# A change to a kernel

A Trainium2 kernel in Tile. Each change is traced through the code before it is run; then its result is given, and at the end why.

## The reference

~~~python
import math
import jax, jax.numpy as jnp
from jax import lax
import numpy as np
D_MODEL = 1024
BATCH = 1
SEQ = 512
DEPTH = 1
CHUNK = 64
LEFT_CHUNKS = 8
BAND = LEFT_CHUNKS + 1
N_HEADS = 16
HEAD_DIM = 64
D_ATTN = N_HEADS * HEAD_DIM
MAX_REL = 128
D_RNN = D_MODEL
N_RG_BLOCKS = 16
RG_BLOCK = D_RNN // N_RG_BLOCKS
CONV_W = 4
RG_C = 8.0
D_FF = ((8 * D_MODEL // 3 + 255) // 256) * 256
IN_COLS = 3 * D_ATTN + 2 * D_RNN + 2 * D_MODEL
EPS = 1e-6
NEG_INF = -1e30
kernel_name = "hybrid_chunked_attn_rglru_gated_block"
def rmsnorm(x, g):
    xf = x.astype(jnp.float32)
    var = jnp.mean(xf * xf, axis=-1, keepdims=True)
    return (xf * lax.rsqrt(var + EPS) * g.astype(jnp.float32)).astype(x.dtype)
def rel_bias_band(table):
    i = jnp.arange(CHUNK)[:, None]
    m = jnp.arange(BAND * CHUNK)[None, :]
    dist = i - m + LEFT_CHUNKS * CHUNK
    idx = jnp.clip(dist, -MAX_REL, MAX_REL) + MAX_REL
    return table[:, idx]
def chunked_band_attention(q, k, v, rel_table):
    B, S, _ = q.shape
    nc = S // CHUNK
    q = q.reshape(B, nc, CHUNK, N_HEADS, HEAD_DIM)
    k = k.reshape(B, nc, CHUNK, N_HEADS, HEAD_DIM)
    v = v.reshape(B, nc, CHUNK, N_HEADS, HEAD_DIM)
    pad = jnp.zeros((B, LEFT_CHUNKS, CHUNK, N_HEADS, HEAD_DIM), k.dtype)
    kp = jnp.concatenate([pad, k], axis=1)
    vp = jnp.concatenate([pad, v], axis=1)
    kb = jnp.concatenate([kp[:, j:j + nc] for j in range(BAND)], axis=2)
    vb = jnp.concatenate([vp[:, j:j + nc] for j in range(BAND)], axis=2)
    scale = 1.0 / math.sqrt(HEAD_DIM)
    s = jnp.einsum('bnqhd,bnkhd->bhnqk', q, kb).astype(jnp.float32) * scale
    s = s + rel_bias_band(rel_table).astype(jnp.float32)[None, :, None, :, :]
    key_chunk = jnp.arange(nc)[:, None] - LEFT_CHUNKS + (jnp.arange(BAND * CHUNK)[None, :] // CHUNK)
    valid = key_chunk >= 0
    s = jnp.where(valid[None, None, :, None, :], s, NEG_INF)
    p = jax.nn.softmax(s, axis=-1).astype(v.dtype)
    o = jnp.einsum('bhnqk,bnkhd->bnqhd', p, vb)
    return o.reshape(B, S, D_ATTN)
def causal_depthwise_conv(x, w, b):
    S = x.shape[1]
    xp = jnp.pad(x, ((0, 0), (CONV_W - 1, 0), (0, 0)))
    y = sum(xp[:, j:j + S] * w[j] for j in range(CONV_W))
    return y + b
def rg_lru(x, w_r, b_r, w_i, b_i, lam):
    B, S, D = x.shape
    xb = x.reshape(B, S, N_RG_BLOCKS, RG_BLOCK)
    r = jax.nn.sigmoid(jnp.einsum('bsnd,nde->bsne', xb, w_r).reshape(B, S, D) + b_r)
    i = jax.nn.sigmoid(jnp.einsum('bsnd,nde->bsne', xb, w_i).reshape(B, S, D) + b_i)
    log_a = -RG_C * r.astype(jnp.float32) * jax.nn.softplus(-lam.astype(jnp.float32))
    a = jnp.exp(log_a)
    mult = jnp.sqrt(-jnp.expm1(2.0 * log_a))
    bx = mult * (i * x).astype(jnp.float32)
    def combine(left, right):
        a1, b1 = left
        a2, b2 = right
        return a1 * a2, a2 * b1 + b2
    _, h = lax.associative_scan(combine, (a, bx), axis=1)
    return h.astype(x.dtype)
def setup_inputs(seed: int = 0) -> dict:
    key = jax.random.key(seed)
    ks = jax.random.split(key, 20)
    L = DEPTH
    def nrm(k, shape, fan_in):
        return jax.random.normal(k, shape, jnp.float32) * (fan_in ** -0.5)
    x = jax.random.normal(ks[0], (BATCH, SEQ, D_MODEL), jnp.float32)
    norm_mix_g = 1.0 + 0.05 * jax.random.normal(ks[1], (L, D_MODEL), jnp.float32)
    w_in = nrm(ks[2], (L, D_MODEL, IN_COLS), D_MODEL)
    b_merge = 0.01 * jax.random.normal(ks[3], (L, 2 * D_MODEL), jnp.float32)
    rel_table = 0.5 * jax.random.normal(ks[4], (L, N_HEADS, 2 * MAX_REL + 1), jnp.float32)
    w_attn_out = nrm(ks[5], (L, D_ATTN, D_MODEL), D_ATTN)
    conv_w = nrm(ks[6], (L, CONV_W, D_RNN), CONV_W)
    conv_b = 0.01 * jax.random.normal(ks[7], (L, D_RNN), jnp.float32)
    w_rg_r = nrm(ks[8], (L, N_RG_BLOCKS, RG_BLOCK, RG_BLOCK), RG_BLOCK)
    b_rg_r = 0.01 * jax.random.normal(ks[9], (L, D_RNN), jnp.float32)
    w_rg_i = nrm(ks[10], (L, N_RG_BLOCKS, RG_BLOCK, RG_BLOCK), RG_BLOCK)
    b_rg_i = 0.01 * jax.random.normal(ks[11], (L, D_RNN), jnp.float32)
    u = jax.random.uniform(ks[12], (L, D_RNN), jnp.float32, 0.9, 0.999)
    a0 = u ** (1.0 / RG_C)
    rg_lambda = jnp.log(a0) - jnp.log1p(-a0)
    w_rnn_out = nrm(ks[13], (L, D_RNN, D_MODEL), D_RNN)
    w_o = nrm(ks[14], (L, D_MODEL, D_MODEL), D_MODEL)
    norm_ffn_g = 1.0 + 0.05 * jax.random.normal(ks[15], (L, D_MODEL), jnp.float32)
    w_ffn_in = nrm(ks[16], (L, D_MODEL, 2 * D_FF), D_MODEL)
    w_ffn_out = nrm(ks[17], (L, D_FF, D_MODEL), D_FF)
    final_norm_g = 1.0 + 0.05 * jax.random.normal(ks[18], (D_MODEL,), jnp.float32)
    return {"x": x, "norm_mix_g": norm_mix_g, "w_in": w_in, "b_merge": b_merge,
            "rel_table": rel_table, "w_attn_out": w_attn_out, "conv_w": conv_w,
            "conv_b": conv_b, "w_rg_r": w_rg_r, "b_rg_r": b_rg_r, "w_rg_i": w_rg_i,
            "b_rg_i": b_rg_i, "rg_lambda": rg_lambda, "w_rnn_out": w_rnn_out, "w_o": w_o,
            "norm_ffn_g": norm_ffn_g, "w_ffn_in": w_ffn_in, "w_ffn_out": w_ffn_out,
            "final_norm_g": final_norm_g}
def reference(x, norm_mix_g, w_in, b_merge, rel_table, w_attn_out, conv_w, conv_b,
              w_rg_r, b_rg_r, w_rg_i, b_rg_i, rg_lambda, w_rnn_out, w_o,
              norm_ffn_g, w_ffn_in, w_ffn_out, final_norm_g):
    h = x
    splits = [D_ATTN, 2 * D_ATTN, 3 * D_ATTN, 3 * D_ATTN + D_RNN,
              3 * D_ATTN + 2 * D_RNN, 3 * D_ATTN + 2 * D_RNN + D_MODEL]
    for l in range(DEPTH):
        xn = rmsnorm(h, norm_mix_g[l])
        u = jnp.einsum('bsd,de->bse', xn, w_in[l])
        q, k, v, xr, gr, ga, gb = jnp.split(u, splits, axis=-1)
        ya = chunked_band_attention(q, k, v, rel_table[l]) @ w_attn_out[l]
        xc = causal_depthwise_conv(xr, conv_w[l], conv_b[l])
        hr = rg_lru(xc, w_rg_r[l], b_rg_r[l], w_rg_i[l], b_rg_i[l], rg_lambda[l])
        yb = (hr * jax.nn.gelu(gr)) @ w_rnn_out[l]
        gates = jax.nn.sigmoid(jnp.concatenate([ga, gb], axis=-1) + b_merge[l])
        g_a, g_b = jnp.split(gates, 2, axis=-1)
        h = h + (g_a * ya + g_b * yb) @ w_o[l]
        hn = rmsnorm(h, norm_ffn_g[l])
        gu = hn @ w_ffn_in[l]
        g, up = jnp.split(gu, 2, axis=-1)
        h = h + (jax.nn.silu(g) * up) @ w_ffn_out[l]
    return rmsnorm(h, final_norm_g)
_drawn_inputs = setup_inputs
def setup_inputs(seed=0):
    import zlib
    import numpy as np
    out = dict(_drawn_inputs(seed))
    spreads = {}
    factors = {'norm_mix_g': 2.9,
     'b_merge': 25.827,
     'conv_b': 3.199,
     'b_rg_r': 38.212,
     'b_rg_i': 34.542,
     'norm_ffn_g': 4.39}
    for name, (base, spread) in spreads.items():
        noise = np.random.default_rng([zlib.crc32(name.encode()), seed]).standard_normal(out[name].shape)
        drawn = base * np.exp(spread * noise) if base else spread * noise
        out[name] = __import__('jax').numpy.asarray(drawn.astype(out[name].dtype))
    for name, factor in factors.items():
        out[name] = (out[name] * factor).astype(out[name].dtype)
    return out
~~~

## The kernel

This version passes the check below. Parts that the changes do not touch are left out, as marked.

~~~python
from contextlib import ExitStack
import concourse.bass as bass
import concourse.tile as tile
from concourse import mybir
from concourse._compat import with_exitstack
from concourse.masks import make_identity
F32 = mybir.dt.float32
F32R = mybir.dt.float32r
AF = mybir.ActivationFunctionType
ALU = mybir.AluOpType
PSUM = bass.MemoryType.PSUM
P = 128
D = 1024
S = 512
KT = D // P
NT = S // P
HEADS = 16
HD = 64
DFF = 2816
FT = DFF // P
MAXREL = 128
EPS = 1e-6
NEG = -1e30
GELU_C = 0.7978845608028654
GELU_A = 0.044715
C_Q, C_K, C_V, C_XR, C_GR, C_GA, C_GB = (i * D for i in range(7))
V_CW, V_CB, V_BR, V_BI, V_LAM, V_BM, V_GF = 0, 32, 40, 48, 56, 64, 80
NV = 88
CW = 256
@with_exitstack
def block_kernel(ctx: ExitStack, tc: tile.TileContext, x, norm_mix_g, w_in, b_merge, rel_table,
# ... lines 32 to 35 left out
    def pool_of(name, bufs=1, side="left"):
        return tc.tile_pool(name=name, bufs=bufs, side=side, reuse_waits="tile")
    def opened(name, bufs=1, side="left"):
        st = ExitStack()
        return st, st.enter_context(pool_of(name, bufs, side))
    cp = ctx.enter_context(pool_of("cp"))
    wp = ctx.enter_context(pool_of("wp", 2))
    tg_ = ctx.enter_context(pool_of("tg", 2))
    xn_stack, xnp = opened("xnT")
    nm_stack, nm = opened("norm")
    rnn_stack, rnp = opened("rnn", 1, "right")
    qk_stack, qkp = opened("qk", 3, "right")
    rw_stack, rw = opened("rw", 2, "right")
    rw2_stack, rw2 = opened("rw2", 2, "right")
    ps = ctx.enter_context(tc.tile_pool(name="ps", bufs=2, space=PSUM))
    dr = ctx.enter_context(tc.tile_pool(name="dr", bufs=1, space=bass.MemoryType.DRAM))
    def f(ap):
        return ap.bitcast(F32)
    def mm_tile(name, tag="mm"):
        return ps.tile([P, S], F32, tag=tag, bufs=4 if tag == "mm" else 2, name=name)
    def mm3(o, sh, sl, mh, ml, start, stop):
        pe.matmul(o, sh, mh, start=start, stop=False)
        pe.matmul(o, sh, ml, start=False, stop=False)
        pe.matmul(o, sl, mh, start=False, stop=stop)
    def split(hi, lo, src):
        act.activation(hi, src, AF.Copy)
        dve.tensor_sub(lo, src, f(hi))
    def split_pair(o, src):
        split(o[:, 0], o[:, 1], src)
    def cols(src, col, width=CW):
        return (src, col, width)
    chunks = []
    index = {}
    strassen = [f"gb{j}" for j in range(2, KT, 2)] + [f"yb{j}" for j in range(0, KT, 2)]
    strassen += [f"f{w}{j}" for j in range(2, FT, 2) for w in "gu"]
    def plan(name, *parts, rows=0, kts=KT):
        index[name] = len(chunks)
        chunks.append((name, parts, rows, kts))
    for j in range(0, KT, 2):
        plan(f"xr{j}", cols(w_in, C_XR + j * P))
        plan(f"gr{j}", cols(w_in, C_GR + j * P))
    def plan_qk(pr):
        plan(f"qk{pr}", cols(w_in, C_Q + pr * P, P), cols(w_in, C_K + pr * P, P))
    def plan_v(gr):
        plan(f"v{gr}", cols(w_in, C_V + gr * CW))
    plan_qk(0)
    for j in range(0, KT, 2):
        plan(f"gb{j}", cols(w_in, C_GB + j * P))
    for j in range(0, KT, 2):
        plan(f"yb{j}", cols(w_rnn_out, j * P))
    plan_v(0)
    for pr in range(1, HEADS // 2):
        plan_qk(pr)
        if pr in (2, 4, 6):
            plan_v(pr // 2)
    for j in range(0, KT, 2):
        plan(f"ga{j}", cols(w_in, C_GA + j * P))
    for j in range(0, KT, 2):
        plan(f"ya{j}", cols(w_attn_out, j * P))
    for cc in (0, 2, 3, 1):
        plan(f"wo{cc}", cols(w_o, cc * CW))
    for j in range(0, FT, 2):
        plan(f"fg{j}", cols(w_ffn_in, j * P))
        plan(f"fu{j}", cols(w_ffn_in, DFF + j * P))
    for cc in range(4):
        for k0 in range(0, FT, KT):
            plan(f"fo{cc}_{k0}", cols(w_ffn_out, cc * CW), rows=k0 * P, kts=min(KT, FT - k0))
    made = []
    whole = slice(0, CW)
    raws = {}
    extra = {}
    def load(name, k):
        _, parts, rows, kts = chunks[index[name]]
        n = min(4, kts - k)
        at = rows + k * P
        pl, bufs = wp, 3
        if name in strassen and name[0] == "f":
            loads[0] += 1
            pl, bufs = (room[0], 1) if loads[0] % 4 == 0 else (wp, 3)
        raw = pl.tile([P, n, CW], F32, tag="raw", bufs=bufs, name=f"raw_{name}_{k}")
        to = 0
        for src, col, width in parts:
            sp.dma_start(out=raw[:, :, to:to + width],
                         in_=src[at:at + n * P, col:col + width].rearrange("(k p) e -> p k e", p=P))
            to += width
        raws[name, k] = raw
# ... lines 122 to 124 left out
    def weight_sums(name):
# ... lines 126 to 128 left out
        r0, r1 = raws.pop((name, 0)), raws.pop((name, 4))
        a11, a21, a12, a22 = r0[:, :, 0:P], r0[:, :, P:CW], r1[:, :, 0:P], r1[:, :, P:CW]
        sc = room[0]
        s21, s34 = (pl.tile([P, 2, 4, P], F32, tag=tag, bufs=1, name=f"{tag}_{name}")
                    for pl, tag in ((tp if name[1] == "b" else sc, "s21"), (sc, "s34")))
        s2, s1, s3, s4 = s21[:, 0], s21[:, 1], s34[:, 0], s34[:, 1]
        dve.tensor_add(s1, a21, a22)
        dve.tensor_sub(s2, s1, a11)
        other = pool if name in ("fg2", "fu2", "fg4") else dve
        other.tensor_sub(s3, a11, a21)
        other.tensor_sub(s4, a12, s2)
        blocks_ = {}
        for group in ((("a11", a11), ("a12", a12)), (("s2", s2), ("s1", s1)), (("s3", s3), ("s4", s4)), (("a22", a22),)):
            pl, tag, bufs = sc, "a22", 1 if name[1] == "b" else 2
            if len(group) == 2:
                slots[0] += name[0] == "f"
                pl, tag, bufs = (sc, "whl", 1) if name[0] == "f" and slots[0] % 5 == 0 else (wp, "whl", 4)
            o = pl.tile([P, len(group), 2, 4, P], F32R, tag=tag, bufs=bufs, name=f"whl_{name}_{group[0][0]}")
            together = group[0][0] in ("s2", "s3") and name != "fg2"
            if together:
                split(o[:, :, 0], o[:, :, 1], (s21 if group[0][0] == "s2" else s34)[:])
            for i, (key, src) in enumerate(group):
                if not together:
                    split(o[:, i, 0], o[:, i, 1], src)
                blocks_[key] = o[:, i]
        return blocks_
    def prefetch(n):
        while len(made) < min(n, len(chunks), index.get(barrier[0], len(chunks))):
            name, parts, rows, kts = chunks[len(made)]
            if name in strassen:
                made.append(weight_sums(name))
                continue
            tiles = []
            for k in range(0, kts, 4):
                n_ = min(4, kts - k)
                if name in extra:
                    hl = extra[name].tile([P, 2, n_, CW], F32R, tag="whl", bufs=4, name=f"whl_{name}_{k}")
                else:
                    hl = wp.tile([P, 2, n_, CW], F32R, tag="whl", bufs=4, name=f"whl_{name}_{k}")
                if (name, k) not in raws:
                    load(name, k)
                raw = raws.pop((name, k))
                if len(made) == 0 and k:
                    act.activation(hl[:, 0], raw[:], AF.Copy)
                    pool.tensor_sub(hl[:, 1], raw[:], f(hl[:, 0]))
                else:
                    split(hl[:, 0], hl[:, 1], raw[:])
                tiles.append(hl)
            made.append(lambda part, k, at, tiles=tiles: tiles[k // 4][:, part, k % 4, at])
    def weights(name, ahead=1):
        prefetch(index[name] + 1 + ahead)
        return made[index[name]]
    def project(o, whl, c, xs, lo=0, hi=S):
        n = len(xs)
        for k in range(n):
            at = slice(c * P, (c + 1) * P)
            mm3(o[:, lo:hi], whl(0, k, at), whl(1, k, at),
                xs[k][:, 0, lo:hi], xs[k][:, 1, lo:hi], k == 0, k == n - 1)
    def block_sums(eng, blk, t, done):
        for i, kh, half, less in ((0, 0, 1, (0, 0)), (1, 1, 1, 0), (3, 1, 0, 1), (2, 1, 1, (0, 1))):
            def terms():
                yield eng.tensor_sub, blk(kh, half, 0), None if less in (0, 1) else blk(*less, 0)
                yield eng.tensor_add, None, blk(kh, half, 1)
                if less not in (0, 1):
                    yield eng.tensor_sub, None, blk(*less, 1)
            for op, one, two in terms():
                n = len(one or two)
                for m in range(n):
                    at = slice(4 // n * m, 4 // n * (m + 1))
                    o = t[i][:, at]
                    op(o, f(one[m]) if one else o, f(two[m]) if two else t[less][:, at])
                    yield
            done(i)
            yield
    def right_side(blk_at, sums):
        out = {f"b{kh + 1}{half + 1}": lambda part, k, kh=kh, half=half: blk_at(kh, half, part, k)
               for kh in range(2) for half in range(2)}
        out.update({f"t{i + 1}": lambda part, k, i=i: sums[i][:, part, k] for i in range(4)})
        return out
    def product(o, w, b, start):
        for k in range(4):
            for i, (wi, bi) in enumerate(((0, 0), (0, 1), (1, 0))):
                pe.matmul(o, w[:, wi, k], b(bi, k), start=start and k == 0 and i == 0,
                          stop=k == 3 and i == 2, skip_group_check=True)
    def block_product(name, i, right, c):
        w = weights(name)
        p = ps.tile([P, 256], F32, tag="mm", bufs=4, name=f"p_{name}")
        q = ps.tile([P, 2, 256], F32, tag="st"[i % 2], bufs=2, name=f"q_{name}")
        a, b = (tg_.tile([P, 2, 256], F32, tag="tg", name=f"keep{n}_{name}") for n in "ab")
        def keep(o, src):
            act.activation(o, src, AF.Copy)
        product(p[:], w["a11"], right["b11"], True)
        keep(a[:, 0], p[:])
        product(q[:, 0], w["a12"], right["b21"], True)
        product(p[:], w["s2"], right["t2"], False)
        keep(a[:, 1], p[:])
        product(q[:, 1], w["s1"], right["t1"], True)
        keep(b[:, 0], q[:, 1])
        product(p[:], w["s3"], right["t3"], False)
        keep(b[:, 1], p[:])
        product(q[:, 1], w["s4"], right["b22"], False)
        dve.tensor_add(c[:, 3], b[:, 0], b[:, 1])
        dve.tensor_add(c[:, 0:2], q[:], a[:])
        product(p[:], w["a22"], right["t4"], False)
        keep(c[:, 2], p[:])
    xt = [nm.tile([P, D], F32, name=f"x{t}") for t in range(NT)]
    for t in range(2):
        sp.dma_start(out=xt[t][:], in_=x[t * P:(t + 1) * P, :])
    idle = tg_.tile([P, S], mybir.dt.bfloat16, tag="tg", name="idle")
    dve.memset(idle[:], 0.0)
    busy = ps.tile([P, S], F32, tag="mm", bufs=4, name="busy")
    for _ in range(16):
        pe.matmul(busy[:], idle[:, 0:P], idle[:], start=True, stop=True)
    gm_r = nm.tile([8, P], F32, name="gm_r")
    act.dma_start(out=gm_r[:], in_=norm_mix_g.rearrange("(t p) -> t p", p=P))
    ident = cp.tile([P, P], F32, name="ident")
    make_identity(nc, ident[:])
    eps_t = cp.tile([P, 1], F32, name="eps_t")
    dve.memset(eps_t[:], EPS)
    warm = cp.tile([P, 1], F32, name="warm")
# ... lines 249 to 255 left out
    for name, w in (("r", w_rg_r), ("i", w_rg_i)):
        raw = nm.tile([P, 8, P], F32, name=f"wrg_raw_{name}")
# ... lines 258 to 262 left out
    vr = nm.tile([NV, P], F32, name="vr")
    sp.dma_start(out=vr[V_CW:V_CW + 32, :], in_=conv_w.rearrange("w (t p) -> (w t) p", p=P))
    for at, vec, n in ((V_CB, conv_b, 8), (V_BR, b_rg_r, 8), (V_BI, b_rg_i, 8), (V_LAM, rg_lambda, 8), (V_BM, b_merge, 16),
                       (V_GF, norm_ffn_g, 8)):
        sp.dma_start(out=vr[at:at + n, :], in_=vec.rearrange("(t p) -> t p", p=P))
    tab = nm.tile([HEADS, 2 * MAXREL + 1], F32, name="tab")
    act.dma_start(out=tab[:], in_=rel_table)
    def rstd(ssq, name):
        sd = cp.tile([P, 1], F32, tag="sd", bufs=4, name=f"sd_{name}")
        act.activation(sd[:], ssq, AF.Sqrt, bias=eps_t[:], scale=1.0 / D)
        rs = cp.tile([P, 1], F32, tag="rs", bufs=4, name=f"rs_{name}")
        dve.reciprocal(rs[:], sd[:])
        return rs
    def norm_half(pl, src, ssq, g, dst, half, name, whole_of=None, then=None):
        xs = []
        for i in range(2):
            t = 2 * half + i
            rs = rstd(ssq[t], f"{name}{t}")
            xsc = pl.tile([P, D], F32, tag="xs", bufs=2, name=f"xs_{name}{t}")
# ... lines 282 to 285 left out
        for jp in range(0, KT, 2):
            pt = ps.tile([P, 2, 256], F32, tag="t", bufs=2, name=f"pt_{name}{half}_{jp}")
# ... lines 288 to 297 left out
    def features(pl, tag, name):
        t = pl.tile([P, KT, 2, S], F32R, tag=tag, name=name)
        return t, [t[:, k] for k in range(KT)]
    ssq = []
    def squares(t):
        junk = nm.tile([P, D], F32, tag="junk", bufs=1, name=f"junk{t}")
        q = cp.tile([P, 1], F32, tag="ssq", bufs=4, name=f"ssq{t}")
        act.activation(junk[:], xt[t][:], AF.Square, accum_out=q[:])
        ssq.append(q[:])
    gm_p = ps.tile([P, S], F32, tag="s", bufs=2, name="gm_p")
    pe.transpose(gm_p[:, 0:8], gm_r[:], ident[0:8, 0:8])
    gm = cp.tile([P, 8], F32, name="gm")
    act.copy(gm[:], gm_p[:, 0:8])
    xn_whole, xnT = features(xnp, "xn", "xnT")
    def xn_at(k, part, half):
        return xnT[k][:, part, half * 256:half * 256 + 256]
# ... lines 314 to 317 left out
    def first_half(name):
        whl = weights(name, 0)
        for c in range(2):
            first[name, c] = mm_tile(f"po_{name}_{c}")
            project(first[name, c], whl, c, xnT, 0, 256)
# ... lines 323 to 327 left out
    vp = ps.tile([P, S], F32, tag="t", bufs=2, name="vp")
    pe.transpose(vp[:, 0:NV], vr[:], ident[0:NV, 0:NV])
    vc = cp.tile([P, NV], F32, name="vc")
    dve.tensor_copy(vc[:], vp[:, 0:NV])
    hb = cp.tile([P, 32], F32, name="hb")
# ... lines 333 to 335 left out
    ext = nm.tile([HEADS, 640], F32, tag="junk", bufs=1, name="ext")
    ext_d = dr.tile([HEADS, 640], F32, name="ext_d")
# ... lines 338 to 340 left out
    def bias_tile(h):
        b = aw.tile([P, S], F32, tag="bias", bufs=2, name=f"bias{h}")
        src = ext_d[h:h + 1, 0:S]
        band = bass.AP(tensor=src.tensor, offset=src.offset, ap=[[1, P], [1, S]])
        sp.dma_start(out=b[:], in_=band)
        pool.memset(b[64:128, 448:512], NEG)
        return b
    def softplus_neg():
        lam = vc[:, V_LAM:V_LAM + 8]
        al = cp.tile([P, 8], F32, name="sp_al")
        act.activation(al[:], lam, AF.Abs)
        e = cp.tile([P, 8], F32, name="sp_e")
        act.activation(e[:], al[:], AF.Exp, scale=-1.0)
        e2 = cp.tile([P, 8], F32, name="sp_e2")
        dve.tensor_scalar(e2[:], e[:], 2.0, None, ALU.add)
        r = cp.tile([P, 8], F32, name="sp_r")
        dve.reciprocal(r[:], e2[:])
        s = cp.tile([P, 8], F32, name="sp_s")
        dve.tensor_mul(s[:], e[:], r[:])
        s2 = cp.tile([P, 8], F32, name="sp_s2")
        dve.tensor_mul(s2[:], s[:], s[:])
        poly = cp.tile([P, 8], F32, name="sp_p")
# ... lines 363 to 369 left out
        neg = cp.tile([P, 8], F32, name="sp_n")
        dve.tensor_scalar(neg[:], lam, -1.0, 0.0, ALU.mult, ALU.max)
        dve.scalar_tensor_tensor(neg[:], poly[:], 2.0, neg[:], ALU.mult, ALU.add)
        sp2 = cp.tile([P, 8], F32, name="sp2")
        dve.tensor_scalar(sp2[:], neg[:], 2.0, None, ALU.mult)
        sp4 = cp.tile([P, 8], F32, name="spm4")
# ... lines 376 to 379 left out
    for name, raw in zip("ri", wrg_raw):
        hl = rw2.tile([P, 2, 8, P], F32R, bufs=1, name=f"wrg_{name}")
# ... lines 382 to 385 left out
    t_stack, tp = opened("sums", 4)
    xn_sums = [None] * 4
    xn_tmp = tp.tile([P, 4, 256], F32, tag="tmp", bufs=1, name="xn_tmp")
    def xn_block(kh, half, part):
        return [xn_whole[:, k:k + 2, part, half * 256:half * 256 + 256] for k in (4 * kh, 4 * kh + 2)]
    def xn_sum(i):
        o = xn_sums[i] = tp.tile([P, 2, 4, 256], F32R, tag="sum", name=f"xn_sum{i}")
        act.activation(o[:, 0], xn_tmp[:], AF.Copy)
        for k in (0, 2):
            pool.tensor_sub(o[:, 1, k:k + 2], xn_tmp[:, k:k + 2], f(o[:, 0, k:k + 2]))
    xn_steps = block_sums(pool, xn_block, [xn_tmp] * 4, xn_sum)
    xn_right = right_side(lambda kh, half, part, k: xn_at(4 * kh + k, part, half), xn_sums)
    u_pairs = []
    def rnn_conv(j, po_xr):
        def tap(w):
            return vc[:, V_CW + 8 * w + j:V_CW + 8 * w + j + 1]
        xc = rw.tile([P, S], F32, tag="xc", name=f"xc{j}")
        act.activation(xc[:], po_xr[:], AF.Identity, bias=vc[:, V_CB + j:V_CB + j + 1], scale=tap(3))
        for d in range(1, 4):
            dve.scalar_tensor_tensor(xc[:, d:S], po_xr[:, 0:S - d], tap(3 - d), xc[:, d:S], ALU.mult, ALU.add)
        xch = rw2.tile([P, 2, S], F32R, tag="xch", name=f"xch{j}")
        act.activation(xch[:, 0], xc[:], AF.Copy)
        pool.tensor_sub(xch[:, 1], xc[:], f(xch[:, 0]))
        return xc, xch
    def rnn_gelu(j, po_gr):
        g = rw.tile([P, S], F32, tag="g", name=f"g{j}")
        act.activation(g[:], po_gr[:], AF.Square, scale=(GELU_C * GELU_A) ** 0.5)
        dve.scalar_tensor_tensor(g[:], g[:], GELU_C, po_gr[:], ALU.add, ALU.mult)
        act.activation(g[:], g[:], AF.Tanh)
        dve.scalar_tensor_tensor(g[:], g[:], 1.0, po_gr[:], ALU.add, ALU.mult)
        return g
    def rnn_gates(j, xc, xch, g):
        gates = []
        for n in range(2):
            po = ps.tile([P, S], F32, tag="s", bufs=2, name=f"rg{j}_{n}")
            mm3(po[:], wrg[n][:, 0, j], wrg[n][:, 1, j], xch[:, 0], xch[:, 1], True, True)
            gt = rw.tile([P, S], F32, tag=f"gt{n}", bufs=(2, 3)[n], name=f"gt{j}_{n}")
# ... lines 423 to 425 left out
        if j % 2 == 0:
            u_pairs.append(rw.tile([P, 2, S], F32, tag="u", bufs=2, name=f"u{j}"))
# ... lines 428 to 431 left out
        a = rw.tile([P, S], F32, tag="a", bufs=3, name=f"a{j}")
# ... lines 433 to 436 left out
    def rnn_scan(j, u, a, ti, g):
        dve.scalar_tensor_tensor(ti[:], ti[:], 0.5, u, ALU.mult, ALU.mult)
        dve.tensor_tensor_scan(u, a[:], ti[:], 0.0, ALU.mult, ALU.add)
        dve.scalar_tensor_tensor(u, u, 0.5, g[:], ALU.mult, ALU.mult)
        if j % 2 == 0:
            rnn_pairs.append(rnp.tile([P, 2, 2, S], F32R, tag="big", bufs=4, name=f"rnn{j}"))
        o = rnn_pairs[-1][:, j % 2]
        act.activation(o[:, 0], u, AF.Copy)
        pool.tensor_sub(o[:, 1], u, f(o[:, 0]))
        return o
# ... lines 447 to 449 left out
    def gates_of(n):
        while len(conv) > n:
            held.append(rnn_gates(*conv.pop(0)))
        if len(held) == 2:
            act.activation(u_pairs[-1][:], u_pairs[-1][:], AF.Sqrt, scale=-1.0)
            while held:
                rnn.append(rnn_scan(*held.pop(0)))
    for j in range(0, KT, 2):
        convs = []
        for c in range(2):
            wx = weights(f"xr{j}", 2)
            if j == 0:
                po = first["xr0", c]
                project(po, wx, c, xnT, 256, S)
            else:
                po = mm_tile(f"po_xr{j + c}")
                project(po, wx, c, xnT)
            convs.append(rnn_conv(j + c, po))
            if j:
                next(xn_steps, None)
                next(xn_steps, None)
            gates_of(1 - c)
        for c in range(2):
            wg = weights(f"gr{j}", 2 if j < 6 else 1)
            if j == 0:
                po = first["gr0", c]
                project(po, wg, c, xnT, 256, S)
            else:
                po = mm_tile(f"po_gr{j + c}", "t")
                project(po, wg, c, xnT)
            conv.append((j + c, *convs[c], rnn_gelu(j + c, po)))
            if j:
                next(xn_steps, None)
                next(xn_steps, None)
    def blocks(ap):
        return ap.rearrange("p (b i) -> p b i", i=P)
    def backwards(ap):
        return blocks(ap)[:, :, ::-1]
    def halves(e):
        own, other = slice(e * HD, e * HD + HD), slice(HD - e * HD, 2 * HD - e * HD)
        return own, other
    qk = {}
    def qk_pool(pr):
        return aw if pr % 2 else qkp
    def q_tile(pr):
        po = mm_tile(f"po_q{pr}")
        project(po, weights(f"qk{pr}"), 0, xnT)
        q = qk_pool(pr).tile([P, 2, S], F32R, tag="qk", bufs=3, name=f"q{pr}")
        for e in range(2):
            own, other = halves(e)
            src = backwards(po[own, :])
            act.activation(blocks(q[own, e]), src, AF.Copy, scale=0.125)
            dve.scalar_tensor_tensor(blocks(q[other, e]), src, 0.125, blocks(f(q[own, e])), ALU.mult, ALU.subtract)
        qk[pr] = [q]
    def k_tile(pr):
        po = mm_tile(f"po_k{pr}")
        project(po, weights(f"qk{pr}"), 1, xnT)
        kh = qk_pool(pr).tile([P, 2, S], F32R, tag="qk", bufs=3, name=f"kh{pr}")
        kl = qk_pool(pr).tile([P, 2, S], F32R, tag="qk", bufs=3, name=f"kl{pr}")
        for e in range(2):
            own, other = halves(e)
            act.activation(kh[own, e], po[own, :], AF.Copy)
            dve.tensor_sub(kl[own, e], po[own, :], f(kh[own, e]))
            act.activation(kh[other, e], po[own, :], AF.Copy)
            pool.tensor_copy(kl[other, e], kl[own, e])
        qk[pr] += [kh, kl]
    def gb_tile(j, o):
        pb = mm_tile(f"po_gb{j}")
        project(pb, weights(f"gb{j - j % 2}", 0), j % 2, xnT)
        gate_b(j, o, pb[:])
    def gate_b(j, o, src):
        act.activation(o, src, AF.Tanh, bias=hb[:, 24 + j:25 + j], scale=0.5)
    for _ in xn_steps:
        pass
    tb = {0: tp.tile([P, 2, S], F32, tag="tmp", bufs=1, name="tb0")}
# ... lines 525 to 529 left out
    gb_tile(1, tb[0][:, 1])
    rw2_stack.close()
    rw_stack.close()
    z_stack, zp = opened("zB", 1, "right")
    gs_stack, gs = opened("gs", 1, "right")
    room[0] = gs
    barrier[0] = "v0"
    prefetch(index["gb2"] + 1)
    def rnn_block(kh, half, part):
        return [o[:, :, part, half * 256:half * 256 + 256] for o in rnn_pairs[2 * kh:2 * kh + 2]]
    rnn_t = [gs.tile([P, 4, 256], F32, name=f"rnn_t{i}") for i in range(4)]
    for _ in block_sums(pool, rnn_block, rnn_t, lambda i: None):
        pass
    zs = [zp.tile([P, 2, S], F32, name=f"zb{j}") for j in range(0, KT, 2)]
    zB = [zs[j // 2][:, j % 2] for j in range(KT)]
    def quarters(t):
        return t[:].rearrange("p a (b c) -> p (a b) c", b=2)
    for j in range(2, KT, 2):
        block_product(f"gb{j}", j // 2, xn_right, quarters(zs[j // 2]))
        for c in range(2):
            gate_b(j + c, zB[j + c], zB[j + c])
        tb[j] = zs[j // 2]
    rnn_sums = []
    for i in range(4):
        rnn_sums.append(tp.tile([P, 2, 4, 256], F32R, tag="sum", name=f"rnn_sum{i}"))
        split(rnn_sums[i][:, 0], rnn_sums[i][:, 1], rnn_t[i][:])
    rnn_right = right_side(lambda kh, half, part, k: rnn[4 * kh + k][:, part, half * 256:half * 256 + 256], rnn_sums)
    for j in range(0, KT, 2):
        y = gs.tile([P, 2, S], F32, tag="y", bufs=1, name=f"yb{j}")
        block_product(f"yb{j}", j // 2, rnn_right, quarters(y))
        dve.scalar_tensor_tensor(zs[j // 2][:], tb[j][:], 1.0, y[:], ALU.add, ALU.mult)
    gs_stack.close()
    t_stack.close()
    barrier[0] = "wo2"
    aw2_stack, aw2 = opened("aw2", 2)
    aw_stack, aw = opened("aw", 2, "right")
    vs = {}
    def v_tile(gr, t):
        wv = weights(f"v{gr}")
        po = mm_tile(f"po_v{gr}_{t}", "mm" if gr else "t")
        for k in range(KT):
            mm3(po[:, 0:256], xnT[k][:, 0, t * P:(t + 1) * P], xnT[k][:, 1, t * P:(t + 1) * P],
                wv(0, k, whole), wv(1, k, whole), k == 0, k == KT - 1)
        v = aw.tile([P, 2, 4, HD], F32R, tag="v", bufs=8, name=f"v{gr}_{t}")
        split(v[:, :, 0::3], v[:, :, 1:3], po[:, 0:256].rearrange("p (a b d) -> p a b d", a=2, b=2))
        vs.setdefault(gr, []).append(v)
    def scores(h):
        pr, e = divmod(h, 2)
        q, kh, kl = qk[pr]
        bias = bias_tile(h)
        lsum = cp.tile([P, NT], F32, tag="lsum", bufs=2, name=f"l{h}")
        nmax = cp.tile([P, NT], F32, tag="nmax", bufs=2, name=f"m{h}")
        rl = cp.tile([P, NT], F32, tag="rl", bufs=2, name=f"rl{h}")
        prob = [aw2.tile([P, (qb + 1) * P], F32, tag=f"p{qb}", name=f"p{h}_{qb}") for qb in range(NT)]
        for qb in range(NT):
            w = (qb + 1) * P
            wm = max(w, 256)
            sc = mm_tile(f"s{h}_{qb}") if qb == 2 else ps.tile([P, S], F32, tag="s", bufs=2, name=f"s{h}_{qb}")
            qs = q[:, e, qb * P:(qb + 1) * P]
            pe.matmul(sc[:, 0:wm], qs, kh[:, e, 0:wm], start=True, stop=False)
            pe.matmul(sc[:, 0:wm], qs, kl[:, e, 0:wm], start=False, stop=True)
            dve.tensor_tensor_reduce(prob[qb][:], sc[:, 0:w], bias[:, S - w:S], -1.0, 3e38, ALU.add, ALU.min, nmax[:, qb:qb + 1])
            act.activation(prob[qb][:], prob[qb][:], AF.Exp, bias=nmax[:, qb:qb + 1], scale=-1.0, accum_out=lsum[:, qb:qb + 1])
        dve.reciprocal(rl[:], lsum[:])
        for qb in range(NT):
            pool.tensor_scalar(prob[qb][:], prob[qb][:], rl[:, qb:qb + 1], 1.0, ALU.mult, ALU.mult)
        return prob
    def transposed(h, prob):
        pp = [aw2.tile([P, 2, S], F32R, tag="pt", bufs=4, name=f"pp{h}_{i}") for i in range(3)]
        pool.memset(f(pp[2][:, :, 256:384]), 0.0)
        for i, kbs in enumerate(((0,), (1,), (2, 3))):
            pt = ps.tile([P, S], F32, tag="t", bufs=2, name=f"pT{h}_{i}")
            for kb in kbs:
                for qb in range(kb, NT):
                    at = qb - min(kb, 2) if kb < 3 else 2
                    pe.transpose(pt[:, at * P:(at + 1) * P], prob[qb][:, kb * P:(kb + 1) * P], ident[:])
            for at, lo, n in (((0, 0, 512),), ((0, 0, 384),), ((0, 0, 256), (384, 256, 128)))[i]:
                split(pp[i][:, 0, at:at + n], pp[i][:, 1, at:at + n], pt[:, lo:lo + n])
        return pp
    aT = []
    aT_pairs = []
    oacc = []
    def weigh(h, pp):
        pr, e = divmod(h, 2)
        own, other = halves(e)
        if e == 0:
            oacc.append(tg_.tile([P, S], F32, tag="tg", name=f"oacc{pr}"))
        acc = oacc[pr]
        po = mm_tile(f"o{h}")
        for kb in range(NT):
            i, lo, n = ((0, 0, 512), (1, 0, 384), (2, 0, 256), (2, 256, 256))[kb]
            st = vs[pr // 2][kb][:, pr % 2, 2 * e:2 * e + 2].rearrange("p a d -> p (a d)")
            for part in range(2):
                pe.matmul(po[:, S - n:S], st, pp[i][:, part, lo:lo + n], start=kb == 0 and part == 0, stop=kb == NT - 1 and part == 1)
        act.activation(acc[own, :], po[other, :], AF.Copy)
        dve.tensor_add(acc[own, :], po[own, :], acc[own, :])
        if e == 1:
            if pr % 2 == 0:
                aT_pairs.append(rnp.tile([P, 2, 2, S], F32R, tag="big", bufs=4, name=f"aT{pr}"))
            o = aT_pairs[-1][:, pr % 2]
            split(blocks(o[:, 0]), blocks(o[:, 1]), backwards(acc[:]))
            aT.append(o)
    ta = []
    def ga_tile(j):
        wa = weights(f"ga{j - j % 2}")
        if j < 4:
            t = aw.tile([P, S], F32, tag="v", bufs=8, name=f"ta{j}")[:]
        elif j % 2 == 0:
            t2 = (aw if j % 4 else qkp).tile([P, 2, S], F32, tag="qk", bufs=3, name=f"ta{j}")
            ta.extend([t2[:, 0], t2[:, 1]])
            t = ta[j]
        else:
            t = ta[j]
        pa = mm_tile(f"po_ga{j}")
        project(pa, wa, j % 2, xnT)
        act.activation(t, pa[:], AF.Tanh, bias=hb[:, 16 + j:17 + j], scale=0.5)
        if j < 4:
            ta.append(t)
    steps = []
    for pr in range(1, HEADS // 2):
        steps.append((1.0, lambda pr=pr: q_tile(pr)))
        steps.append((1.0, lambda pr=pr: k_tile(pr)))
        if pr in (2, 4, 6):
            for t in range(NT):
                steps.append((0.5, lambda pr=pr, t=t: v_tile(pr // 2, t)))
    qkv = sum(s[0] for s in steps)
    for j in range(KT):
        steps.append((1.0, lambda j=j: ga_tile(j)))
    spent = 0.0
    def fill(upto):
        nonlocal spent
        while steps and spent < upto:
            w, what = steps.pop(0)
            what()
            spent += w
# ... lines 665 to 667 left out
    for h in range(HEADS):
        pp = transposed(h, prob)
        if h + 1 < HEADS:
            prob = scores(h + 1)
        if h < 12:
            fill(min(qkv, qkv * (h + 0.9) / 12))
        else:
            fill(qkv + (1, 3, 5, 8)[h - 12])
        weigh(h, pp)
        if h < 12:
            fill(min(qkv, qkv * (h + 1.3) / 12))
        else:
            fill(qkv + (2, 4, 6, 8)[h - 12])
    aw2_stack.close()
    wo_stack, wop = opened("wo", 4)
    extra["wo2"] = extra["wo3"] = wop
    barrier[0] = "fg2"
    _, mT = features(xnp, "xn", "mT")
    for j in range(KT):
        py = mm_tile(f"po_ya{j}")
        project(py, weights(f"ya{j - j % 2}"), j % 2, aT)
        dve.scalar_tensor_tensor(ta[j], ta[j], 1.0, py[:], ALU.add, ALU.mult)
        dve.tensor_add(ta[j], ta[j], zB[j])
        split_pair(mT[j], ta[j])
    aw_stack.close()
    z_stack.close()
    qk_stack.close()
    rnn_stack.close()
    hp = ctx.enter_context(pool_of("h", 1, "right"))
    hn_stack, hnp = opened("hnT", 1, "right")
    ht = [hp.tile([P, D], F32, name=f"h{t}") for t in range(NT)]
    for t in range(NT):
        act.dma_start(out=ht[t][:], in_=x[t * P:(t + 1) * P, :])
    x32_stack, x32p = opened("x32", 1, "right")
    bl = {(kh, half): (x32p if (kh, half) == (0, 1) else hnp).tile([P, 2, 4, 256], F32R, name=f"hn{kh}{half}")
          for kh in range(2) for half in range(2)}
    x32 = [x32p.tile([P, 2, S], F32, name=f"x32_{i}") for i in range(4)]
    def f_at(k, half):
        return x32[k // 2][:, k % 2, half * 256:half * 256 + 256]
    def hn_at(k, part, half):
        return bl[k // 4, half][:, part, k % 4]
    hsq = []
    prefetch(index["wo1"] + 1)
    for t in range(NT):
        q4 = cp.tile([P, 4], F32, tag="hsq4", bufs=2, name=f"hsq4_{t}")
        for cc in (0, 2, 3, 1) if t == 0 else range(4):
            wo = weights(f"wo{cc}", 0)
            po = mm_tile(f"po_h{cc}_{t}")
            for k in range(KT):
                mm3(po[:, 0:CW], mT[k][:, 0, t * P:(t + 1) * P], mT[k][:, 1, t * P:(t + 1) * P],
                    wo(0, k, whole), wo(1, k, whole), k == 0, k == KT - 1)
            hs = ht[t][:, cc * CW:(cc + 1) * CW]
            dve.scalar_tensor_tensor(hs, po[:, 0:CW], 0.5, hs, ALU.mult, ALU.add)
            junk = tg_.tile([P, CW], F32, tag="tg", name=f"hj{t}_{cc}")
            act.activation(junk[:], hs, AF.Square, accum_out=q4[:, cc:cc + 1])
        q = cp.tile([P, 1], F32, tag="ssq", bufs=4, name=f"hsq{t}")
        dve.tensor_reduce(q[:], q4[:], mybir.AxisListType.X, ALU.add)
        hsq.append(q[:])
        if t == 1:
            norm_half(x32p, ht, hsq, gf, hn_at, 0, "ffn", f_at)
    wo_stack.close()
    xn_stack.close()
    acp = ctx.enter_context(pool_of("act", 13))
    bt_stack, btp = opened("bt")
    act2 = []
    def act_tile(j):
        o = acp.tile([P, 2, S], F32, tag="act", name=f"act{j}")
        act2.append(o)
        return o
    def swiglu_gate(pg, j):
        tg = tg_.tile([P, S], F32, tag="tg", name=f"tf{j}")
        act.activation(tg[:], pg[:], AF.Silu)
        return tg
    def project_half(o, whl, c, half):
        at = slice(c * P, (c + 1) * P)
        for k in range(KT):
            mm3(o[:, half * 256:half * 256 + 256], whl(0, k, at), whl(1, k, at),
                hn_at(k, 0, half), hn_at(k, 1, half), k == 0, k == KT - 1)
    first = [mm_tile(f"po_f{i}") for i in range(4)]
    for i, name in enumerate(("fg0", "fg0")):
        project_half(first[i], weights(name), i % 2, 0)
    norm_half(x32p, ht, hsq, gf, hn_at, 1, "ffn", f_at, AF.Silu)
    for i, name in enumerate(("fu0", "fu0")):
        project_half(first[2 + i], weights(name, 0), i % 2, 0)
    def sums(name):
        t = acp.tile([P, 4, 256], F32, tag="act", name=f"sum_{name}")
        return t
    def of_x(kh, half, i):
        return x32[2 * kh + i][:, :, half * 256:half * 256 + 256]
    def halves_of(dst, op, in0, in1):
        for i in range(2):
            op(dst[:, 2 * i:2 * i + 2], in0(i), in1(i))
    def own_half(t):
        return lambda i: t[:, 2 * i:2 * i + 2]
    t1, t2, t3, t4 = (sums(f"t{i}") for i in range(1, 5))
# ... lines 763 to 767 left out
    for i, t in enumerate((t1, t2, t3, t4)):
        o = btp.tile([P, 2, 4, 256], F32R, name=f"bt{i}")
# ... lines 770 to 774 left out
    sc_stack, sc = opened("sc", 2)
# ... lines 776 to 785 left out
    def split_act(i):
        o = act2[i]
        pl, bufs = (acp, 13) if i == 0 else (ohp, 6) if i < 7 else (op, 4)
        hi = pl.tile([P, 2, S], F32R, tag="act", bufs=bufs, name=f"act_hi{i}")
        lo = acp.tile([P, 2, S], F32R, tag="act", bufs=13, name=f"act_lo{i}")
        act.activation(hi[:], o[:], AF.Copy)
        (pool if i in (0, 1, 2, 4) else dve).tensor_sub(lo[:], o[:], f(hi[:]))
        for c in range(2):
            actT[2 * i + c] = (hi[:, c], lo[:, c])
    for j in range(2, FT, 2):
        if j == FT - 2:
            split_act(0)
        g, u = (sc.tile([P, 4, 256], F32, tag=f"c{w}", name=f"c_{w}{j}") for w in "gu")
# ... lines 799 to 812 left out
    g_fin = op.tile([P, D], F32, bufs=1, name="g_fin")
    act.dma_start(out=g_fin[:], in_=final_norm_g.partition_broadcast(P))
    osq = [cp.tile([P, 4], F32, name=f"osq{t}") for t in range(NT)]
    def out_tile(cc, t, po, k0, wf):
        for k in range(min(KT, FT - k0)):
            kk = k0 + k
            mm3(po[:, 0:CW], actT[kk][0][:, t * P:(t + 1) * P], actT[kk][1][:, t * P:(t + 1) * P],
                wf(0, k, whole), wf(1, k, whole), kk == 0, kk == FT - 1)
    def h_out(cc, t, po):
        hs = ht[t][:, cc * CW:(cc + 1) * CW]
        dve.tensor_add(hs, po[:, 0:CW], hs)
        junk = op.tile([P, CW], F32, tag="junk", bufs=2, name=f"oj{t}_{cc}")
        act.activation(junk[:], hs, AF.Square, accum_out=osq[t][:, cc:cc + 1])
        pool.tensor_mul(hs, hs, g_fin[:, cc * CW:(cc + 1) * CW])
    ks = list(range(0, FT, KT))
    for cc in range(3):
        tags = ((("mm", 4),) * 4, (("s", 2), ("s", 2), ("t", 2), ("t", 2)))[cc % 2]
        pos = [ps.tile([P, S], F32, tag=tag, bufs=nb, name=f"po_out{cc}_{t}") for t, (tag, nb) in enumerate(tags)]
        for k0 in ks:
# ... lines 832 to 840 left out
    for t in range(NT):
        po = ps.tile([P, S], F32, tag="s" if t < 2 else "t", bufs=2, name=f"po_out3_{t}")
        for k0, wf in zip(ks, wfs):
            out_tile(3, t, po, k0, wf)
        part = cp.tile([P, 1], F32, tag="part", bufs=2, name=f"part{t}")
# ... lines 846 to 849 left out
        junk = op.tile([P, CW], F32, tag="junk", bufs=2, name=f"oj{t}_3")
        act.activation(junk[:], hs, AF.Square, accum_out=osq[t][:, 3:4])
        dve.tensor_mul(hs, hs, g_fin[:, 3 * CW:])
        sd = cp.tile([P, 1], F32, tag="sd", bufs=4, name=f"osd{t}")
        act.activation(sd[:], osq[t][:, 3:4], AF.Sqrt, bias=part[:], scale=1.0 / D)
        rs = cp.tile([P, 1], F32, tag="rs", bufs=4, name=f"ors{t}")
# ... lines 856 to 860 left out
_INS = ["x", "norm_mix_g", "w_in", "b_merge", "rel_table", "w_attn_out", "conv_w", "conv_b", "w_rg_r", "b_rg_r",
        "w_rg_i", "b_rg_i", "rg_lambda", "w_rnn_out", "w_o", "norm_ffn_g", "w_ffn_in", "w_ffn_out", "final_norm_g"]
def kernel(**inputs):
# ... lines 864 to 868 left out
    for name in _INS:
# ... lines 870 to 873 left out
        args.append(nc.dram_tensor(f"in_{name}_dram", a.shape, mybir.dt.from_np(a.dtype), kind="ExternalInput").ap())
    args.append(nc.dram_tensor("out_0_dram", (S, D), F32, kind="ExternalOutput").ap())
# ... lines 876 to 880 left out
~~~

## The check

Each version is built for the chip and then run in the instruction-level simulator with its race detector on. The run must end, and the outputs must be finite and agree with the reference within bounds. A version can fail by a data race, a semaphore race, a deadlock, NaN or inf, wrong values, a read of memory that it has not written, or a refusal by the build. The simulator fills memory that was never written with NaN and refuses most reads of bytes that still belong to an earlier tile. Tile gives a tile its slot at its first write; tiles of one tag take their slots in the order in which the code first writes them, while other ready work may be reordered; a deadlock over slots is found when the kernel is built. The race detector takes semaphore waits and drains, with what follows from them, as order. Queue order serves between TensorE's matmuls and transposes, except in the row-tile case below; on another engine it does not order a compute instruction's write after an earlier compute instruction's read, whatever the distance. It also counts as data races, when nothing orders them, two engines on one PSUM bank and 32-partition quadrant, reads included; two matmuls from different row tiles of one tiling mode into one bank and quadrant; and two Pool instructions in which different Q7 cores both read or both write the same 16 partitions, the cores being counted from each operand's start partition. A wait on an engine's compute instruction covers its earlier compute instructions. Most reads of SBUF or PSUM bytes last written under another tensor's name are refused, padding included.

## Change 1, to the kernel above

~~~diff
--- before.py
+++ after.py
@@ -66,7 +66,7 @@
         return (src, col, width)
     chunks = []
     index = {}
-    strassen = [f"gb{j}" for j in range(2, KT, 2)] + [f"yb{j}" for j in range(0, KT, 2)]
+    strassen = [f"gb{j}" for j in range(2, KT, 2)] + [f"ga{j}" for j in range(0, KT - 2, 2)] + [f"yb{j}" for j in range(0, KT, 2)]
     strassen += [f"f{w}{j}" for j in range(2, FT, 2) for w in "gu"]
     def plan(name, *parts, rows=0, kts=KT):
         index[name] = len(chunks)
@@ -81,6 +81,8 @@
     plan_qk(0)
     for j in range(0, KT, 2):
         plan(f"gb{j}", cols(w_in, C_GB + j * P))
+    for j in range(0, KT - 2, 2):
+        plan(f"ga{j}", cols(w_in, C_GA + j * P))
     for j in range(0, KT, 2):
         plan(f"yb{j}", cols(w_rnn_out, j * P))
     plan_v(0)
@@ -88,8 +90,7 @@
         plan_qk(pr)
         if pr in (2, 4, 6):
             plan_v(pr // 2)
-    for j in range(0, KT, 2):
-        plan(f"ga{j}", cols(w_in, C_GA + j * P))
+    plan("ga6", cols(w_in, C_GA + 6 * P))
     for j in range(0, KT, 2):
         plan(f"ya{j}", cols(w_attn_out, j * P))
     for cc in (0, 2, 3, 1):
@@ -130,7 +131,7 @@
         a11, a21, a12, a22 = r0[:, :, 0:P], r0[:, :, P:CW], r1[:, :, 0:P], r1[:, :, P:CW]
         sc = room[0]
         s21, s34 = (pl.tile([P, 2, 4, P], F32, tag=tag, bufs=1, name=f"{tag}_{name}")
-                    for pl, tag in ((tp if name[1] == "b" else sc, "s21"), (sc, "s34")))
+                    for pl, tag in ((sc if name[0] == "f" else tp, "s21"), (sc, "s34")))
         s2, s1, s3, s4 = s21[:, 0], s21[:, 1], s34[:, 0], s34[:, 1]
         dve.tensor_add(s1, a21, a22)
         dve.tensor_sub(s2, s1, a11)
@@ -139,7 +140,7 @@
         other.tensor_sub(s4, a12, s2)
         blocks_ = {}
         for group in ((("a11", a11), ("a12", a12)), (("s2", s2), ("s1", s1)), (("s3", s3), ("s4", s4)), (("a22", a22),)):
-            pl, tag, bufs = sc, "a22", 1 if name[1] == "b" else 2
+            pl, tag, bufs = sc, "a22", 1 + (name[0] == "f")
             if len(group) == 2:
                 slots[0] += name[0] == "f"
                 pl, tag, bufs = (sc, "whl", 1) if name[0] == "f" and slots[0] % 5 == 0 else (wp, "whl", 4)
@@ -178,12 +179,12 @@
     def weights(name, ahead=1):
         prefetch(index[name] + 1 + ahead)
         return made[index[name]]
-    def project(o, whl, c, xs, lo=0, hi=S):
+    def project(o, whl, c, xs, lo=0, hi=S, k0=0, last=True):
         n = len(xs)
-        for k in range(n):
+        for k in range(k0, n):
             at = slice(c * P, (c + 1) * P)
             mm3(o[:, lo:hi], whl(0, k, at), whl(1, k, at),
-                xs[k][:, 0, lo:hi], xs[k][:, 1, lo:hi], k == 0, k == n - 1)
+                xs[k][:, 0, lo:hi], xs[k][:, 1, lo:hi], k == 0, last and k == n - 1)
     def block_sums(eng, blk, t, done):
         for i, kh, half, less in ((0, 0, 1, (0, 0)), (1, 1, 1, 0), (3, 1, 0, 1), (2, 1, 1, (0, 1))):
             def terms():
@@ -517,6 +518,8 @@
         pb = mm_tile(f"po_gb{j}")
         project(pb, weights(f"gb{j - j % 2}", 0), j % 2, xnT)
         gate_b(j, o, pb[:])
+    def gate_a(j, o, src):
+        act.activation(o, src, AF.Tanh, bias=hb[:, 16 + j:17 + j], scale=0.5)
     def gate_b(j, o, src):
         act.activation(o, src, AF.Tanh, bias=hb[:, 24 + j:25 + j], scale=0.5)
     for _ in xn_steps:
@@ -531,13 +534,14 @@
     rw2_stack.close()
     rw_stack.close()
     z_stack, zp = opened("zB", 1, "right")
+    ta_stack, tap = opened("ta", 1, "right")
     gs_stack, gs = opened("gs", 1, "right")
     room[0] = gs
     barrier[0] = "v0"
     prefetch(index["gb2"] + 1)
     def rnn_block(kh, half, part):
         return [o[:, :, part, half * 256:half * 256 + 256] for o in rnn_pairs[2 * kh:2 * kh + 2]]
-    rnn_t = [gs.tile([P, 4, 256], F32, name=f"rnn_t{i}") for i in range(4)]
+    rnn_t = [gs.tile([P, 4, 256], F32, tag=f"rnn_t{i}", name=f"rnn_t{i}") for i in range(4)]
     for _ in block_sums(pool, rnn_block, rnn_t, lambda i: None):
         pass
     zs = [zp.tile([P, 2, S], F32, name=f"zb{j}") for j in range(0, KT, 2)]
@@ -549,13 +553,19 @@
         for c in range(2):
             gate_b(j + c, zB[j + c], zB[j + c])
         tb[j] = zs[j // 2]
+    ta_pairs = [tap.tile([P, 2, S], F32, name=f"ta{j}") for j in range(0, KT - 2, 2)]
+    ta = [t[:, c] for t in ta_pairs for c in range(2)]
+    for j in range(0, KT - 2, 2):
+        block_product(f"ga{j}", j // 2, xn_right, quarters(ta_pairs[j // 2]))
+        for c in range(2):
+            gate_a(j + c, ta[j + c], ta[j + c])
     rnn_sums = []
     for i in range(4):
         rnn_sums.append(tp.tile([P, 2, 4, 256], F32R, tag="sum", name=f"rnn_sum{i}"))
         split(rnn_sums[i][:, 0], rnn_sums[i][:, 1], rnn_t[i][:])
     rnn_right = right_side(lambda kh, half, part, k: rnn[4 * kh + k][:, part, half * 256:half * 256 + 256], rnn_sums)
     for j in range(0, KT, 2):
-        y = gs.tile([P, 2, S], F32, tag="y", bufs=1, name=f"yb{j}")
+        y = gs.tile([P, 2, S], F32, tag="rnn_t0", name=f"yb{j}")
         block_product(f"yb{j}", j // 2, rnn_right, quarters(y))
         dve.scalar_tensor_tensor(zs[j // 2][:], tb[j][:], 1.0, y[:], ALU.add, ALU.mult)
     gs_stack.close()
@@ -629,22 +639,17 @@
             o = aT_pairs[-1][:, pr % 2]
             split(blocks(o[:, 0]), blocks(o[:, 1]), backwards(acc[:]))
             aT.append(o)
-    ta = []
     def ga_tile(j):
-        wa = weights(f"ga{j - j % 2}")
-        if j < 4:
-            t = aw.tile([P, S], F32, tag="v", bufs=8, name=f"ta{j}")[:]
-        elif j % 2 == 0:
-            t2 = (aw if j % 4 else qkp).tile([P, 2, S], F32, tag="qk", bufs=3, name=f"ta{j}")
-            ta.extend([t2[:, 0], t2[:, 1]])
-            t = ta[j]
-        else:
-            t = ta[j]
+        if j % 2 == 0:
+            t = qkp.tile([P, 2, S], F32, tag="qk", bufs=3, name=f"ta{j}")
+            ta.extend(t[:, c] for c in range(2))
         pa = mm_tile(f"po_ga{j}")
-        project(pa, wa, j % 2, xnT)
-        act.activation(t, pa[:], AF.Tanh, bias=hb[:, 16 + j:17 + j], scale=0.5)
-        if j < 4:
-            ta.append(t)
+        project(pa, weights(f"ga{j - j % 2}"), j % 2, xnT)
+        gate_a(j, ta[j], pa[:])
+    py_first = []
+    def ya_start(j):
+        py_first.append(mm_tile(f"po_ya{j}"))
+        project(py_first[j], weights("ya0"), j, aT, last=False)
     steps = []
     for pr in range(1, HEADS // 2):
         steps.append((1.0, lambda pr=pr: q_tile(pr)))
@@ -653,8 +658,7 @@
             for t in range(NT):
                 steps.append((0.5, lambda pr=pr, t=t: v_tile(pr // 2, t)))
     qkv = sum(s[0] for s in steps)
-    for j in range(KT):
-        steps.append((1.0, lambda j=j: ga_tile(j)))
+    steps += [(1.0, lambda: ga_tile(6)), (1.0, lambda: ga_tile(7)), (1.0, lambda: ya_start(0)), (1.0, lambda: ya_start(1))]
     spent = 0.0
     def fill(upto):
         nonlocal spent
@@ -669,27 +673,26 @@
         pp = transposed(h, prob)
         if h + 1 < HEADS:
             prob = scores(h + 1)
-        if h < 12:
-            fill(min(qkv, qkv * (h + 0.9) / 12))
-        else:
-            fill(qkv + (1, 3, 5, 8)[h - 12])
+        fill(qkv * (h + 0.9) / 13 if h < 13 else qkv + h - 12)
         weigh(h, pp)
-        if h < 12:
-            fill(min(qkv, qkv * (h + 1.3) / 12))
-        else:
-            fill(qkv + (2, 4, 6, 8)[h - 12])
+        fill(min(qkv, qkv * (h + 1.3) / 13) if h < 15 else qkv + 4)
     aw2_stack.close()
     wo_stack, wop = opened("wo", 4)
     extra["wo2"] = extra["wo3"] = wop
     barrier[0] = "fg2"
     _, mT = features(xnp, "xn", "mT")
     for j in range(KT):
-        py = mm_tile(f"po_ya{j}")
-        project(py, weights(f"ya{j - j % 2}"), j % 2, aT)
+        if j < 2:
+            py = py_first[j]
+            project(py, weights("ya0"), j, aT, k0=KT - 1)
+        else:
+            py = mm_tile(f"po_ya{j}")
+            project(py, weights(f"ya{j - j % 2}"), j % 2, aT)
         dve.scalar_tensor_tensor(ta[j], ta[j], 1.0, py[:], ALU.add, ALU.mult)
         dve.tensor_add(ta[j], ta[j], zB[j])
         split_pair(mT[j], ta[j])
     aw_stack.close()
+    ta_stack.close()
     z_stack.close()
     qk_stack.close()
     rnn_stack.close()
~~~

### Trace

1. The diff, hunk by hunk.
- `strassen` gains ga0, ga2, ga4. `plan` moves them between the gb and yb chunks; ga6 stays after the qk/v chunks.
- `weight_sums`: s21 goes to `tp` for every non-"f" name, and a22 keeps bufs 1 for them.
- `project` gains `k0` and `last`.
- `gate_a` is new: a Tanh with bias `hb[:, 16+j]`.
- Pool `ta` is opened on the right, three [P,2,512] F32 tiles. The rnn_t tiles get tags, and y now uses tag `rnn_t0` in place of "y".
- Three block products for ga0/2/4 run before the rnn sums.
- `ga_tile` serves only j = 6 and 7, in the `qkp` tag "qk". `ya_start(0)` and `ya_start(1)` are new steps.
- `fill` is paced by 13, then by `qkv + h - 12`, ending at `qkv + 4`.
- The ya loop finishes tiles 0 and 1 with `k0=KT - 1`. `ta_stack` is closed.

2. Chunk order. Do the consumers ask in plan order? gb2, gb4 and gb6 are asked for, then ga0, ga2, ga4, then yb. `barrier[0] = "v0"` lies after yb, so ahead=1 prefetch never crosses it. For "ga0", `name[0]` is "g", so s21 goes to `tp`, which is still open, and a22 keeps bufs 1 in `gs`. The `load` test on "f" is unaffected. Lines 126-128 of `weight_sums` are left out and are not guessed at. The order is consistent.

3. Slots of the sums. The xn sums fill tag "sum" (4 bufs) in `tp`. The ga products read `xn_right` before `rnn_sum0..3` are first written in the code, so each new sum waits on reads that were emitted earlier. No cycle arises. For y in `rnn_t0`: the last reader of rnn_t0 is the `split` into rnn_sum0, and y is first written in `block_product("yb0")`, after it. The next y waits on the previous `scalar_tensor_tensor`. That closes the tag change.

4. Ga products. `quarters(ta_pairs[j//2])` gives [P,4,256]. c[:,3], c[:,0:2] and c[:,2] are all written before `gate_a` reads `ta[j+c]`, the same layout as zs. i = 0, 1, 2 picks PSUM tags "s", "t", "s", and the q and p tiles are separate tiles as before. `gate_a` is an SBUF-to-SBUF ACT operation, which is legal. Every byte of ta has a writer first.

5. Space, per partition, at the gs phase.
- Left: xnT 32 KiB, whl 4×8 = 32, raw 3×4 = 12, tg 2×2 = 4, tp 4×8+4+4 = 40: 120 KiB, plus cp.
- Right after: rnn 32, qk 12, z 16, ta 12, gs 16+4+4 = 24: 96 KiB.
- The sum is 216 KiB plus cp (221,184 bytes). Before it was 208 KiB plus cp, since y was 4 KiB and ta absent.

The skill's SBUF page gives 224 KiB active and about 208 usable after the scratch, yet the old sum already exceeds 208 with cp, and that version builds. So the builder's limit is above 208 KiB plus cp. With cp about 2 KiB (ident 512 bytes, vc 352, hb 128, osq and many small tiles), 218 KiB lies under 224. The wo phase gives 80+32 on the left and 32+12+16+12+32 on the right, again 216 plus cp. A refusal is possible but not shown.

6. Pool nesting on the right: z, ta, gs open in turn and gs closes; aw opens above ta. At the end aw, ta, z, qk, rnn close. It is a stack.

7. Pacing. qkv = 14×1.0 + 12×0.5 = 20. Does every qk pair exist before `scores` wants it?
- `scores(2)` is at h=1. After h=0 the bound is 20×1.3/13 = 2, so q1 and k1 are done.
- `scores(8)` is at h=7 and needs 10. After h=6 the bound is 20×7.3/13 = 11.2.
- `scores(14)` is at h=13 and needs 20. At h=12 the bound is 19.85, spent stands at 19 before k7, and k7 runs to reach 20.
- V for weigh(4) needs 6, with 7.5 given; weigh(8) needs 12, with 13.7; weigh(12) needs 18, with 19.85.

The dictionary lookups all succeed.

8. qk slots for ta6: `qkp` last held pair 6, read by `scores(12)` and `scores(13)`, the latter emitted at h=12. ga_tile(6) comes at h=13, later. `ta` has six entries, so `ta.extend` puts ta[6] and ta[7] in place.

9. Does `ya_start` accumulate the right k range for both tiles? `project` has `n = len(xs)` and `for k in range(k0, n)`, and xs is `aT`, which grows in `weigh` at `aT.append(o)` for e == 1. The last trips:
- h=13: fill(21) runs ga_tile(6). weigh(13) appends, and len(aT) = 7.
- h=14: fill(22) runs ga_tile(7). weigh(14) has e = 0 and appends nothing.
- h=15: fill(23) runs ya_start(0) before weigh(15), with len(aT) = 7: k = 0..6, stop never set.
- weigh(15) then appends aT[7], so len(aT) = 8.
- `fill(... if h < 15 else qkv + 4)` = fill(24) comes after weigh(15). It runs ya_start(1) with len(aT) = 8: k = 0..7.

10. The finish: for j < 2, `project(py, weights("ya0"), j, aT, k0=KT - 1)` runs k = 7, with start False because k is not 0. Tile 0 gets k 0..6 plus 7, which is right. Tile 1 gets k 0..7 and then 7 again. By the skill's PSUM page, a matmul without `first_mm` adds where the has_written bit is set, and the earlier matmuls set it. So features 128..255 of ya hold the contribution of heads 14 and 15 twice. Could anything truncate the first call? `last=False` only clears stop, and `range(k0, n)` has no upper bound argument. Nothing does.

11. Size of the error. One of eight equal contributions is doubled in 128 of 1024 columns, an error of about a third of ya's spread there. `norm_mix_g` is scaled by 2.9, so q and k are large, the softmax is peaked, and ya is of order one or more. The columns pass through the gate and w_o into every output feature, giving relative errors of some percent, while the kernel splits operands into hi and lo to stay near fp32. The values remain finite.

12. PSUM holding. py_first[0] keeps an "mm" slot of 4 while o15, po_ya1 and later py tiles use the others. The reader of each is emitted in order, so no slot cycle appears. Weights of ya0 and ya2 fill the four whl slots, and ya4 is asked for only at j=2, after ya0's last read is emitted. This place closes.

13. Weighing. The double count in ya tile 1 is certain on every schedule. A space refusal is only possible, as the old total shows the limit to be above 208 KiB. No race, unwritten read or deadlock was found in the printed lines. The forecast is a build that completes, a run that ends, and finite outputs that differ from the reference.

Verdict before the run: it gives wrong values (chance of passing: 4 in 100).

### Result

The version gave wrong values.

~~~text
output 0 (1, 512, 1024): relative error 7.935e-02 (under 2e-2 is asked for); farthest at (0, 1, 324): 0.4278537929058075 for -0.1293862760066986
~~~

## Trying a fix

Steps 9 and 10 found this fault: `ya_start(1)` runs after `weigh(15)`, so k = 7 is added twice; the 7.935e-02 of output 0, against 2e-2, fits that. The early call needs a fixed end at KT - 1; bounding its operand list supplies it on any pacing.

~~~diff
--- before.py
+++ after.py
@@ -650,5 +650,5 @@
     def ya_start(j):
         py_first.append(mm_tile(f"po_ya{j}"))
-        project(py_first[j], weights("ya0"), j, aT, last=False)
+        project(py_first[j], weights("ya0"), j, aT[:KT - 1], last=False)
     steps = []
     for pr in range(1, HEADS // 2):
~~~

Both early calls now run k = 0..6, since `aT` holds seven entries before `weigh(15)` and the slice hides the eighth after it. The finishing calls add k = 7 once with stop set. No tile, slot or byte of space changes; three matmuls disappear. The failed run already passed the build and ended, so a second value error hidden under 7.935e-02 is the remaining risk, and the gate products showed none on reading. Chance of passing: 94 in 100.

The patched version passed the check.

The run confirms the patch, which cures the fault: each early call now stops at k = 6 and the finishing call adds k = 7 once. The patched version was not run on a chip. "On any pacing" in the cause is too broad: `aT[:KT - 1]` sets an upper end, and a call before `weigh(13, ...)` has appended would still miss terms. Nothing of the change is given up.

## Why change 1 failed

The rule comes from the code: `project` runs `for k in range(k0, n)` with `n = len(xs)`, so a call that receives the live list `aT` gets its range from the moment at which it is emitted. Before the change, the ya loop ran after all heads, when `aT` was complete, and each tile was summed in a single call.

A chip would add the term twice too (not run): this is arithmetic, not a checker's objection.

The trace in hindsight. The forecast was right. Step 9 decided it, by counting the entries of `aT` at each early call, and step 10 followed the consequence into the finishing call; step 9 holds, and so does step 10's conclusion. One remark in step 10 is false as worded: `range(k0, n)` does have an upper bound, `n`, the length of the list handed over, and the patch works through it.

The result settles step 5's doubt: the version built, so space was enough for 216 KiB plus cp. Step 5's figure for cp, "about 2 KiB", was an estimate. Step 2 left open the lines of `weight_sums` that are not printed. Step 11's "some percent" was an estimate, and the run bears it out. The patched version differs by one line and leaves the tiles, tags and steps that the trace closed as they were.

To carry over. When an accumulation is split into an early part and a finishing part and the early part takes its range from the length of a list still being filled, count that length at each call, on both sides of the append, and check that the two ranges meet without overlap.
